# A change to a kernel

A Trainium2 kernel in raw Bass. Each change is traced through the code before it is run; then its result is given, and at the end why.

## The inputs

From the reference program:

~~~python
D_MODEL = 2048
BATCH = 1
SEQ = 512
DEPTH = 1
DEC_BATCH = 8
DEC_SEQ = 1
PAST_LEN = 4096
PAGE_SIZE = 128
N_GROUPS = 4
G_WIDTH = D_MODEL // N_GROUPS
A_CONV = 3
RET_HEADS = 4
RET_DK = G_WIDTH // RET_HEADS
RET_DV = G_WIDTH // RET_HEADS
RET_CHUNK = 128
ROPE_BASE = 10000.0
RWKV_HEAD = 64
RWKV_HEADS = G_WIDTH // RWKV_HEAD
W_LORA = 64
A_LORA = 64
G_LORA = 128
SHIFT_W = 3 * G_WIDTH + W_LORA + A_LORA + G_LORA
RWKV_GN_EPS = 64e-5
D_CONV = 31
N_MEM = 256
XA_HEADS = 4
XA_HD = D_MODEL // XA_HEADS
D_FF = 4 * D_MODEL
A_COLS = 3 * G_WIDTH
B_COLS = 4 * G_WIDTH
C_COLS = SHIFT_W
D_COLS = 2 * G_WIDTH
P_IN = A_COLS + B_COLS + C_COLS + D_COLS
EPS = 1e-6
kernel_name = 'hybrid_parallel_groups_decoder_step'
~~~

The reference program's inputs, by name, type and shape:

~~~text
x_prompt: float32 [1, 512, 2048]
x_sample: float32 [8, 1, 2048]
mem_prompt: float32 [1, 256, 2048]
state_conv_a: float32 [1, 8, 2, 512]
state_ret: float32 [1, 8, 4, 128, 128]
state_shift: float32 [1, 8, 1792]
state_wkv: float32 [1, 8, 8, 64, 64]
state_conv_d: float32 [1, 8, 30, 512]
cache_mem_k: float32 [1, 8, 256, 4, 512]
cache_mem_v: float32 [1, 8, 256, 4, 512]
g_mix: float32 [1, 2048]
w_in: float32 [1, 2048, 6400]
conv_a_w: float32 [1, 3, 512]
mu_c: float32 [1, 1792]
w0: float32 [1, 512]
w2: float32 [1, 64, 512]
a0: float32 [1, 512]
a2: float32 [1, 64, 512]
g2: float32 [1, 128, 512]
k_k: float32 [1, 512]
k_a: float32 [1, 512]
r_k: float32 [1, 512]
lnx_g: float32 [1, 512]
lnx_b: float32 [1, 512]
conv_d_w: float32 [1, 31, 512]
conv_d_b: float32 [1, 512]
ln_d_g: float32 [1, 512]
ln_d_b: float32 [1, 512]
w_out: float32 [1, 2048, 2048]
g_xa: float32 [1, 2048]
g_mem: float32 [1, 2048]
wq_x: float32 [1, 2048, 2048]
wk_x: float32 [1, 2048, 2048]
wv_x: float32 [1, 2048, 2048]
wo_x: float32 [1, 2048, 2048]
g_mlp: float32 [1, 2048]
w_up: float32 [1, 2048, 8192]
w_down: float32 [1, 8192, 2048]
g_final: float32 [2048]
~~~

## The kernel

This version passes the check below. Parts that the changes do not touch are left out, as marked.

~~~python
from contextlib import ExitStack
import numpy as np
import concourse.bass as bass
from concourse import mybir
F32 = mybir.dt.float32
F32R = mybir.dt.float32r
ACT = mybir.ActivationFunctionType
ALU = mybir.AluOpType
AX = mybir.AxisListType.X
P = 128
DM = 2048
KT = DM // P
# ... lines 13 to 15 left out
H2 = T // 2
# ... lines 17 to 31 left out
FB = 8
# ... lines 33 to 37 left out
U_O = U_Q + 2 * KT
U_MLP = U_O + 2 * KT
QT = FT // 2
UPG = FB * QT
DQ = KT // 4
GROUPS = UPG + FB * DQ
SEVEN = 7
# ... lines 45 to 117 left out
OFF_Y = W_COLS - KT * T
# ... lines 119 to 130 left out
def program(nc, A, O):
    ctx = ExitStack()
    with ctx:
        sems = {}
        def S(name):
            if name not in sems:
                sems[name] = ctx.enter_context(nc.semaphore(name))
            return sems[name]
# ... lines 139 to 160 left out
        with nc.sbuf_tensor("work", [P, W_COLS], F32) as work:
            pass
        with ExitStack() as over_work:
            xs = [over_work.enter_context(nc.sbuf_tensor(f"xs{p}", [P, 2, UK, H2], F32R)) for p in range(SEVEN)]
        with nc.sbuf_tensor("ub", [P, 2, SEVEN, 2, QT, H2], F32R) as ub:
# ... lines 166 to 169 left out
        with nc.sbuf_tensor("ul", [P, 2, 8, H2], F32R) as ul, nc.sbuf_tensor("uh", [P, 2, SEVEN, H2], F32R) as uh:
# ... lines 171 to 173 left out
        sb("after", [P, 2 * FT * T - 2 * KT * NM])
# ... lines 175 to 179 left out
        ud = nc.dram_tensor("u_scratch", [FB, P, SEVEN, 2, QT, H2], F32, kind="Internal").ap()
        def wk(off, *dims):
            n = int(np.prod(dims))
            v = work[:, off:off + n]
            if len(dims) == 2:
                v = v.rearrange("p (a b) -> p a b", a=dims[0])
            if len(dims) == 3:
                v = v.rearrange("p (a b c) -> p a b c", a=dims[0], b=dims[1])
            if len(dims) == 4:
                v = v.rearrange("p (a b c d) -> p a b c d", a=dims[0], b=dims[1], c=dims[2])
            return v
# ... lines 191 to 210 left out
        hi_ready, lo_ready, unit_done, evac = S("hi_ready"), S("lo_ready"), S("unit_done"), S("evac")
# ... lines 212 to 478 left out
        def b_act(act, h, step):
# ... lines 480 to 485 left out
            if step == 5:
                act.wait_ge(S("ret_loaded"), 16 * (h + 1))
                nc.scalar.activation(b_st, b_st, ACT.Copy, scale=gam[h]).then_inc(copies, 1)
# ... lines 489 to 672 left out
        def evict(dve, n):
            dve.wait_ge(unit_done, 2 * n + U_IN + 2)
# ... lines 675 to 742 left out
        def c_act(act, lane):
            act.wait_ge(S("a_u"), 1 + 2 * GT)
            act.wait_ge(unit_done, U_OUT)
# ... lines 746 to 753 left out
            for n in range(2):
                act.wait_ge(S("c_turned"), n + 1)
                nc.scalar.activation(cs_T[:, 16 * n:16 * n + 16, :], w_banks[1][:, 2 * n:2 * n + 2, :].rearrange("p q (b j) -> p (q b) j", b=8),
                                     ACT.Copy).then_inc(S("c_t"), 1)
# ... lines 758 to 763 left out
            def main(i, z, step):
# ... lines 765 to 770 left out
                if step == 1:
                    act.wait_ge(products, nth(BY_PE, i, "bk"))
                    nc.scalar.activation(w_nat[z][:, 0:2, :, :], quarter(z, 0), ACT.Copy).then_inc(copies, 1)
                for l in range(1, LEVELS):
                    if step == 2 * l + 1:
                        act.wait_ge(products, nth(BY_PE, i, f"W{l}"))
                        nc.scalar.activation(w_W[z], quarter(z, 0, 0), ACT.Copy).then_inc(copies, 1)
                if step == 12:
                    act.wait_ge(products, nth(BY_PE, i, "rhs"))
                    nc.scalar.activation(w_Y[z], quarter(z, 1, 0), ACT.Copy).then_inc(copies, 1)
                if step == 13:
                    act.wait_ge(products, nth(BY_PE, i, "sol"))
                    nc.scalar.activation(w_UD[z][:, 0, :, :], quarter(z, 0, 0), ACT.Copy, scale=-1.0).then_inc(copies, 1)
# ... lines 784 to 949 left out
        def c_dve(dve, lane):
            V = nc.vector
            dve.wait_ge(unit_done, U_OUT)
# ... lines 953 to 1261 left out
        def dve_out(dve, h):
            for d in range(HT):
                dve.wait_ge(S("t_o"), h * HT + d + 1)
                nc.vector.tensor_copy(Y[:, h * HT + d, 0:NP], mp[:, d % 2, :]).then_inc(S("t_out"), 1)
        def dve_sample_norm(dve, lane, h):
            V = nc.vector
            dve.wait_ge(S("cache_used"), piece("k", h, 7) + 1)
            lane.done(V.tensor_reduce(s_m[:, 0:1], mp[:, 3, 0:NM], AX, ALU.max))
            lane.tell(V.tensor_scalar(s_m[:, 1:2], s_m[:, 0:1], -XA_SCALE, None, ALU.mult), S("s_bias"), h + 1)
            dve.wait_ge(S("s_exp"), h + 1)
            lane.done(V.reciprocal(s_m[:, 2:3], s_m[:, 2:3]))
            lane.tell(V.tensor_scalar(s_r, s_r, s_m[:, 2:3], None, ALU.mult), S("s_norm"), h + 1)
        def dve_sample_probs(dve, lane, h):
            dve.wait_ge(S("s_tr"), h + 1)
            cols = mp[:, 3, NM:2 * NM].rearrange("p (m j r) -> p m j r", m=2, j=4)
            lane.done(nc.vector.tensor_copy(p_s[:, :, 0:4, 0], cols[:, :, :, 0]))
            lane.tell(nc.vector.tensor_copy(p_s[:, :, 4:8, 1], cols[:, :, :, 1]), S("s_p"), h + 1)
        def dve_rows(dve, lane, h):
            dve.wait_ge(S("cache_used"), piece("v", h, 7) + 1)
            lane.tell(nc.vector.tensor_copy(o_r, mp[:, 2, :]), S("s_rows"), h + 1)
        def dve_attn(dve, lane, step):
            h, j = step // PH, step % PH
            if j == 0:
                if h:
                    dve_spread_q(dve, lane, h)
                    dve_back(dve, lane, h - 1)
                dve_norm(dve, lane, h)
            if j == 2:
                dve_probs(dve, h)
            if j == 3:
                dve_out(dve, h)
                dve_sample_norm(dve, lane, h)
            if j == 4:
                dve_sample_probs(dve, lane, h)
            if j == 7:
                dve_rows(dve, lane, h)
        R = Y
        G4 = wk(OFF_X, KT, T)
        g_half = tuple(tuple(G4[:, UK * k:UK * k + UK, H2 * t:H2 * t + H2] for t in range(2)) for k in range(2))
        t_new, t_two, t_three, t_four = (wk(4160 * p + 2080, UK, H2) for p in (2, 1, 3, 6))
        tail_rows = xs[5][:, :, :, :].rearrange("p a k t -> p (a k t)").rearrange("p (k b t) -> p k b t", k=UK, b=2)
        xs_hi = [xs[p][:, 0, :, :] for p in XPOS]
        xs_lo = [xs[p][:, 1, :, :] for p in XPOS]
        xs_hi[5], xs_lo[5] = tail_rows[:, :, 1, :], tail_rows[:, :, 0, :]
        xs_from = (g_half[0][0], t_new, t_two, t_three, g_half[1][1], g_half[1][0], t_four)
        F = wk(OFF_Y, 2, 8, H2)
        rsw = wk(OFF_Y + 7800, 2, H2)
        u2 = wk(29120, 2, H2)
        w_c = wk(29640, H2)
        D = wk(OFF_Y, KT * T).rearrange("p (d q m t n) -> p d q m t n", d=DQ, q=2, m=2, t=2)
        acc_f, rstd_f = wk(0, 2, H2), wk(T, 2, H2)
        sq_f = wk(2 * T, 2, 2, 2 * H2)
        sq_l = wk(6 * T, 2, 2, 2, H2)
        s_f = wk(10 * T, 2, T)
        u_landed = [S(f"u_landed{b}") for b in range(2)]
        u_first = [S(f"u_first{c}") for c in range(4)]
        landed_sem = raw_landed + [S("raw4_landed")]
        landed_base = [16 * (U_MLP // RING)] * RING + [0]
        T_O = 2 * KT + IN_T + 2 * KT
        m_evac = S("m_evac")
        EV_UP = ("u2", "w", "c22", "cross")
        EV_DOWN = ("w", "u2", "du", "c22", "c_fin", "a_fin", "d_fin")
        def ev(g, what):
# ... lines 1325 to 1330 stand in the diff
            return raw4[:, :] if r % DEEP == RING else raw[:, r % DEEP, :]
        def sums_of(n):
            return sums4[:, :] if n % DEEP == RING else sums[:, n % DEEP, :]
        def lo_of(n):
            return lo4[:, :] if n % DEEP == RING else lo[:, n % DEEP, :]
        def hi_of(n):
            return hi[:, n % RING, :]
        A11, A21, A22, A12 = range(4)
        RAW_OF = {0: A11, 5: A12, 6: A22}
        def source(n):
            g, i = n // SEVEN, n % SEVEN
            return raw_of(4 * g + RAW_OF[i]) if i in RAW_OF else sums_of(n)
        def landed(eng, g, a):
            r = 4 * g + a
            eng.wait_ge(landed_sem[r % DEEP], landed_base[r % DEEP] + 16 * (r // DEEP + 1))
        def low_slot_free(eng, n):
            if n >= DEEP:
                eng.wait_ge(unit_done, U_MLP + n - DEEP + 1)
            elif n == RING:
                eng.wait_ge(unit_done, U_O + 4)
            else:
                eng.wait_ge(unit_done, U_MLP + n - RING + 1)
        def pa(z):
            return gp[:, 0, z, 0:H2]
        def pb(z):
            return gp[:, 1, z, 0:H2]
        def pc_(z):
            return mp[:, 2 * z, 0:H2]
        def pd(z):
            return mp[:, 2 * z + 1, 0:H2]
        two_a, two_b = gp[:, 0, :, 0:H2], gp[:, 1, :, 0:H2]
        two_c, two_d = mp[:, 0:2, 0:H2], mp[:, 2:4, 0:H2]
        block = ctx.enter_context(nc.Block())
        @block.sync
        def _(sp):
            def load(w, n, u, s):
                sp.wait_ge(hi_ready, u - (RING - 1))
                sp.wait_ge(lo_ready, u - (RING - 1))
                sp.dma_start(raw[:, s, :], w[bass.ds(n, 1)].rearrange("a p n -> (a p) n")).then_inc(raw_landed[s], 16)
            def spill(c):
                sp.wait_ge(evac, 2 * KT + IN_T + 4 * c + 6)
                sp.dma_start(xt[:, 4 * c:4 * c + 4, :], X[:, 4 * c:4 * c + 4, :]).then_inc(S(f"x_spilled{c}"), 16)
            def spill_again(c):
                sp.wait_ge(evac, T_O + 4 * c + 6)
                sp.dma_start(xt[:, 4 * c:4 * c + 4, :], R[:, 4 * c:4 * c + 4, :]).then_inc(S(f"x_spilled{c}"), 16)
            for s in range(RING):
                if s in (1, 2):
                    sp.wait_ge(S(f"mem_loaded{2 * s - 2}"), 16)
                sp.dma_start(raw[:, s, :], A["w_k"][s]).then_inc(raw_landed[s], 16)
            for name, u0, first in (("w_k", U_KV, 1), ("w_v", U_KV + 2 * KT, 0), ("w_in", U_IN, 0), ("w_out", U_OUT, 0)):
                for i in range(first, A[name].shape[0] // RING):
                    for s in range(RING):
                        n = i * RING + s
                        if name == "w_out" and n in (16, 24):
                            spill(n // 8 - 2)
                        if name == "w_k" and n % 2 == 0 and n <= 10:
                            c = n // 2 - 2
                            sp.dma_start(X[:, 4 * c:4 * c + 4, :], A["x_t"][:, 4 * c:4 * c + 4, :]).then_inc(S(f"x_loaded{c}"), 16)
                        if name == "w_k" and n == 14:
                            for const, t in (("swap", swap), ("blk", blk), ("eye2", eye2), ("m_lt", m_lt),
                                             ("m_le", m_le), ("m_lv", m_lv), ("notfirst", notfirst)):
                                c, w = CST[const]
                                sp.dma_start(t[:, :], A["consts"][:, c:c + w]).then_inc(S("const_loaded"), 16)
                        load(A[name], 2 * SLOTS[n // 2] + n % 2 if name == "w_in" else n, n + u0, s)
            for w in range(4 * KT):
                if w == 0:
                    spill(2)
                if w == 6:
                    spill(3)
                if w == 8:
                    sp.wait_ge(S("xl"), KT + at("xl", "o"))
                    sp.wait_ge(S("ss"), 3)
                    for c in range(4):
                        sp.wait_ge(S(f"x_spilled{c}"), 16)
                    head_load(sp, 0)
                    head_load(sp, 1)
                if w == 13:
                    sp.wait_ge(S("s_q"), 1)
                if w == 20:
                    head_load(sp, 2)
                if w == 28:
                    head_load(sp, 3)
                if w >= 2 * KT + 14 and (w - 2 * KT - 14) % 8 == 0:
                    spill_again((w - 2 * KT - 14) // 8)
                for n in range(16 * 4):
                    step = n // 16 * PH + (n % 16 // 2 if n % 16 < 8 else 5 + (n % 8) // 3)
                    if w == min(step + 13, 2 * KT + 4):
                        cache_load(sp, n)
                load(A["w_q" if w < 2 * KT else "w_o"], w % (2 * KT), U_Q + w, w % RING)
            for g in range(GROUPS):
                for a in (A11, A21, A22, A12):
                    r = 4 * g + a
                    if r == 5:
                        spill_again(3)
                    if r < RING:
                        sp.wait_ge(lo_ready, U_MLP - RING + r + 1)
                    elif r == RING:
                        sp.wait_ge(unit_done, U_O + 4)
                    elif a == A11:
                        sp.wait_ge(S("m_lo"), SEVEN * (g - 2) + 6)
                    elif a == A12:
                        sp.wait_ge(S("m_lo"), SEVEN * (g - 1) + 7)
                    else:
                        sp.wait_ge(S("m_sum"), 4 * (g - 1) + 3)
                    if g < UPG:
                        n = 2 * ((g // QT) * FT + g % QT + (QT if a in (A21, A22) else 0)) + (a in (A12, A22))
                        src = A["w_up"][n:n + 1].rearrange("a p n -> (a p) n")
                        dst = raw_of(r)
                    else:
                        f, dq = (g - UPG) // DQ, (g - UPG) % DQ
                        n = f * KT + 4 * dq + (a in (A21, A22))
                        c0 = 512 * (a in (A12, A22))
                        src = A["w_down"][n:n + 3:2, :, c0:c0 + 512].rearrange("a p n -> p a n")
                        dst = raw_of(r).rearrange("p (a n) -> p a n", a=2)
                    sp.dma_start(dst, src).then_inc(landed_sem[r % DEEP], 16)
        @block.gpsimd
        def _(pool):
            pool.wait_ge(lo_ready, RING)
            for i in range(1, U_MLP // RING):
                for s in range(RING):
                    pool.wait_ge(hi_ready, i * RING + (s + 1))
                    nc.gpsimd.tensor_tensor(lo[:, s, :], raw[:, s, :], hi[:, s, :].bitcast(F32), ALU.subtract).then_inc(lo_ready, 1)
            def u_load(f, i):
                pool.dma_start(ub[:, f % 2, UPOS[i], :, :, :].bitcast(F32), ud[f, :, KIND[i], :, :, :]).then_inc(u_landed[f % 2] if f else u_first[i // 2], 16)
            for z in range(2):
                pool.wait_ge(S(f"u_stored{z}"), 64)
# ... lines 1457 to 1475 stand in the diff
                    pool.dma_start(D[:, dq, :, :, :, :].rearrange("p q m t n -> p (q m) (t n)"), xt[:, 4 * dq:4 * dq + 4, :],
                                   accum_op=ALU.add, max_dma_last_dim=4 * T).then_inc(S("x_added"), 16)
        @block.tensor
        def _(pe):
            def product(t, par, units, u, moving, cols, ready=None, base=0, then=None, each=None):
                pe.wait_ge(evac, t + 1)
                last_unit = len(units) - 1
                for q, (s, k0) in enumerate(units):
                    pe.wait_ge(lo_ready, u + (q + 1))
                    for kt in range(UK):
                        if ready is not None:
                            pe.wait_ge(ready, base + k0 + kt + 1)
                        wh = hi[:, s, kt * P:(kt + 1) * P]
                        wl = lo[:, s, kt * P:(kt + 1) * P]
                        xhi, xlo = moving(k0 + kt)
                        for h, (c0, c1) in enumerate(cols):
                            for w, m, a, b in ((wh, xhi, kt == 0 and q == 0, False), (wh, xlo, False, False),
                                               (wl, xhi, False, kt == UK - 1 and q == last_unit)):
                                last = nc.tensor.matmul(gp[:, par, h, 0:c1 - c0], w, m[:, c0:c1], start=a, stop=b)
                        if each:
                            each(k0 + kt)
                    last.then_inc(unit_done, 1)
                    if then:
                        then(q)
            def x_moving(k):
                return xh[:, k, :], xl[:, k, :]
            def m_moving(k):
                return mh[:, k, :], ml[:, k, :]
            def u_moving(k):
                return uh[:, k, :], ul[:, k, :]
            two = ((0, H2), (H2, T))
            def gemm_tile(name, n, t0, u0, moving=x_moving, cols=two, then=None, each=None):
                product(n + t0, n % 2, ((2 * (n % 2), 0), (2 * (n % 2) + 1, UK)), 2 * n + u0, moving, cols,
                        S("xl") if n == 0 else None, at("xl", name), then, each)
            def sum_squares(name, n, cols):
                pe.wait_ge(S("acc"), n + at("acc", name))
                for h, (c0, c1) in enumerate(cols):
                    last = nc.tensor.matmul(mp[:, h, 0:c1 - c0], ones[:, :], acc[:, c0:c1], start=True, stop=True)
                return last
            def turn_values(n):
                pe.wait_ge(evac, KT + n + 3)
                if n >= 2:
                    pe.wait_ge(S("v_turned"), n - 1)
                for m in range(2):
                    last = nc.tensor.transpose(mp[:, 2 + n % 2, m * P:(m + 1) * P], stg[:, n % 2, m * P:(m + 1) * P], ident[:, :])
                last.then_inc(S("v_tr"), 1)
            def part(n, q, kt0, kt1, base=None):
                s = 2 * n + q
                pe.wait_ge(lo_ready, U_O + s + 1)
                for kt in range(kt0, kt1):
                    k = q * UK + kt
                    if base is not None:
                        pe.wait_ge(S("xl"), base + k + 1)
                    for h, (c0, c1) in enumerate(two):
                        for w, m, a, b in ((hi, xh, k == 0, False), (hi, xl, False, False), (lo, xh, False, k == KT - 1)):
                            last = nc.tensor.matmul(gp[:, n, h, 0:H2], w[:, s, kt * P:(kt + 1) * P], m[:, k, c0:c1], start=a, stop=b)
                if n == 0 and q == 0:
                    last.then_inc(unit_done, 1)
                return last
            mem = ((0, NM),)
            def gram(k):
                for b in range(2):
                    rows = Mm[:, k, b * P:(b + 1) * P]
# ... lines 1539 to 1580 left out
            part(0, 1, UK // 2, UK, at("xl", "a")).then_inc(unit_done, 2)
            part(1, 1, UK // 2, UK).then_inc(unit_done, 1)
            for n in range(2, KT):
                gemm_tile("a", n, t0 + 2 * KT, U_O)
            def chain(g, i, bank, k0, nk, xhi, xlo, start):
                n = SEVEN * g + i
# ... lines 1587 to 1592 left out
            def seven_up(g):
                z = g % 2
                for i, bank in enumerate((pa(z), pc_(z), pb(z), pd(z), pc_(z), pa(z), pd(z))):
                    pe.wait_ge(S("m_lo"), SEVEN * g + i + 1)
                    if g == 0:
                        pe.wait_ge(S("xl"), at("xl", "m") + i + 1)
                    if i == 0 and g >= 2:
                        pe.wait_ge(S("m_a"), g - 1)
# ... lines 1601 to 1604 left out
                    if i == 1 and g >= 2:
                        pe.wait_ge(m_evac, ev(g - 2, "cross"))
                    if i == 2 and g >= 2:
                        pe.wait_ge(m_evac, ev(g - 2, "u2"))
                    if i == 4:
                        pe.wait_ge(m_evac, ev(g, "w"))
                    if i == 5:
                        pe.wait_ge(S("m_t"), g + 1)
                    if i == 6:
                        pe.wait_ge(m_evac, ev(g, "c22"))
                    chain(g, i, bank, 0, UK, xs_hi[i], xs_lo[i], i < 4).then_inc(unit_done, 1)
# ... lines 1616 to 1620 left out
            def seven_down(g):
                d = g - UPG
                f, dq = d // DQ, d % DQ
                for i, bank in enumerate((two_a, two_c, two_b, two_d, two_c, two_a, two_d)):
                    pe.wait_ge(S("m_lo"), SEVEN * g + i + 1)
                    if d == 0:
                        pe.wait_ge(u_first[i // 2], 32 if i < 6 else 16)
                    elif dq == 0 and i == 0:
                        pe.wait_ge(u_landed[f % 2], 16 * SEVEN * ((f + 1) // 2))
                    if i == 0:
                        pe.wait_ge(S("m_a"), UPG)
                        if d:
                            pe.wait_ge(m_evac, ev(g - 1, "a_fin"))
                    if i == 1:
                        pe.wait_ge(m_evac, ev(g - 1, "c_fin" if d else "cross"))
                    if i == 2:
                        pe.wait_ge(m_evac, ev(g - 1, "u2"))
                    if i == 3 and d:
                        pe.wait_ge(m_evac, ev(g - 1, "d_fin"))
                    if i == 4:
                        pe.wait_ge(m_evac, ev(g, "w"))
                    if i == 5:
                        pe.wait_ge(S("m_t"), g + 1)
                    if i == 6:
                        pe.wait_ge(m_evac, ev(g, "c22"))
                    for q in range(2):
                        last = chain(g, i, bank[:, q, :], QT * q, QT, ub[:, f % 2, UPOS[i], 0, :, :], ub[:, f % 2, UPOS[i], 1, :, :], i < 4)
                    last.then_inc(unit_done, 1)
            for g in range(UPG):
                seven_up(g)
            for g in range(UPG, GROUPS):
                seven_down(g)
            for h in (1, 0):
                pe.wait_ge(S("acc"), at("acc", "f") + 2 - h)
                if h == 1:
                    pe.wait_ge(m_evac, ev(GROUPS - 1, "c_fin"))
                nc.tensor.matmul(mp[:, h, 0:H2], ones[:, :], acc_f[:, h, :], start=True, stop=True).then_inc(S("ss"), 1)
        @block.scalar
        def _(act):
            lane = Lane(act, S("act_lane"))
            def split(i, ubase, s):
                act.wait_ge(raw_landed[s], i * 16 + 16 * (ubase // RING + 1))
                if not (isinstance(i, int) and ubase + RING * i < RING):
                    act.wait_ge(unit_done, i * RING + (ubase + s - (RING - 1)))
                nc.scalar.activation(hi[:, s, :], raw[:, s, :], ACT.Copy).then_inc(hi_ready, 1)
            def squares_and_hi(name, src, n, g, do_sq=True):
                for k in range(KT):
# ... lines 1668 to 1672 left out
                    nc.scalar.activation(xh[:, k, 0:n], src(k), ACT.Copy, scale=sc).then_inc(S("xh"), 1)
# ... lines 1674 to 1690 left out
            for k in range(KT):
                if k % 4 == 0:
                    act.wait_ge(S(f"mem_loaded{k // 4}"), 16)
                nc.scalar.activation(mh[:, k, :], Mm[:, k, :], ACT.Copy, scale=pr("g_mem", k)).then_inc(S("xh"), 1)
# ... lines 1695 to 1699 left out
            for n in range(2 * KT):
# ... lines 1701 to 1711 left out
                if n < KT:
# ... lines 1713 to 1716 left out
                    nc.scalar.activation(xh[:, n, :], X[:, n, :], ACT.Copy, scale=pr("g_mix", n)).then_inc(S("xh"), 1)
# ... lines 1718 to 1732 left out
            def hi_of_x(k, g):
                nc.scalar.activation(xh[:, k, :], X[:, k, :], ACT.Copy, scale=pr(g, k)).then_inc(S("xh"), 1)
            def residual(t0, u0, name, g, after):
                for n in range(KT):
# ... lines 1737 to 1739 left out
                    else:
                        act.wait_ge(unit_done, after - 1)
# ... lines 1742 to 1753 left out
            def hi_of_y(h):
                act.wait_ge(S("t_out"), HT * (h + 1))
                act.wait_ge(S("s_out"), h + 1)
                for k in range(h * HT, (h + 1) * HT):
                    nc.scalar.activation(xh[:, k, :], Y[:, k, :], ACT.Copy).then_inc(S("xh"), 1)
# ... lines 1759 to 1762 left out
            act.wait_ge(unit_done, U_O)
# ... lines 1764 to 1776 left out
            def m_hi(n):
                g, i = n // SEVEN, n % SEVEN
                if n >= SEVEN * GROUPS:
# ... lines 1780 to 1784 left out
                act.wait_ge(unit_done, U_MLP + n - RING + 1)
                nc.scalar.activation(hi_of(n), source(n), ACT.Copy).then_inc(hi_ready, 1)
            def x_hi(i):
                nc.scalar.activation(xs_hi[i], xs_from[i], ACT.Copy).then_inc(S("xh"), 1)
            def square_and_scale(n):
                act.wait_ge(evac, T_O + n + 3)
                nc.scalar.activation(G4[:, n, :], R[:, n, :], ACT.Copy, scale=pr("g_mlp", n)).then_inc(S("gs"), 1)
# ... lines 1792 to 1802 left out
            act.wait_ge(unit_done, U_O + 31)
# ... lines 1804 to 1813 left out
            def u_hi(g):
                act.wait_ge(S("m_usum"), 4 * g + 3)
                if g == 0:
                    act.wait_ge(S("x_spilled2"), 32)
                    act.wait_ge(S("x_spilled3"), 32)
                nc.scalar.activation(uh[:, g % 2, :, :], F[:, g % 2, 1:8, :], ACT.Copy).then_inc(S("m_uhi"), 1)
            def u_store(g):
                f, j, z = g // QT, g % QT, g % 2
                act.wait_ge(S("m_uhi"), g + 1)
                act.dma_start(ud[f, :, :, 0, j, :], uh[:, z, :, :].bitcast(F32)).then_inc(S(f"u_stored{z}"), 16)
                act.wait_ge(S("m_usum"), 4 * g + 4)
                act.dma_start(ud[f, :, :, 1, j, :], ul[:, z, 1:8, :].bitcast(F32)).then_inc(S(f"u_stored{z}"), 16)
            def first_copy(g):
                act.wait_ge(unit_done, U_MLP + SEVEN * g + 1)
                if g < UPG:
                    if g:
                        act.wait_ge(m_evac, ev(g - 1, "cross"))
                    nc.scalar.activation(u2[:, 0, :], pa(g % 2), ACT.Copy).then_inc(S("m_t"), 1)
                else:
                    act.wait_ge(m_evac, ev(g - 1, "cross" if g == UPG else "du"))
                    nc.scalar.activation(u2, two_a, ACT.Copy).then_inc(S("m_t"), 1)
            def last_copy(g):
                act.wait_ge(unit_done, U_MLP + SEVEN * g + 6)
                if g >= 2:
                    act.wait_ge(S(f"u_stored{g % 2}"), 32 * (g // 2))
                else:
                    act.wait_ge(S(f"x_spilled{g}"), 32)
                nc.scalar.activation(F[:, g % 2, 3, :], pa(g % 2), ACT.Copy).then_inc(S("m_a"), 1)
            act.wait_ge(S("xt"), 3)
            x_hi(2)
            m_hi(3)
            x_hi(3)
            first_copy(0)
            m_hi(4)
            act.wait_ge(S("xl"), at("xl", "m") + 1)
            x_hi(4)
            m_hi(5)
            act.wait_ge(S("xl"), at("xl", "m") + 5)
            x_hi(5)
            m_hi(6)
            act.wait_ge(S("xt"), 4)
            act.wait_ge(S("ss"), 4)
            act.wait_ge(S("x_spilled3"), 32)
            for h in range(2):
                nc.scalar.activation(rsw[:, 1 - h, :], mp[:, 2 + h, 0:H2], ACT.Sqrt, scale=1.0 / DM, bias=epst[:, 0:1]).then_inc(S("root"), 1)
            x_hi(6)
            for i in range(7, 9):
                m_hi(i)
            last_copy(0)
            m_hi(9)
            for g in range(1, GROUPS):
                n = SEVEN * g
                m_hi(n + 3)
                first_copy(g)
                m_hi(n + 4)
                if g <= UPG:
                    hid_square(g - 1)
                m_hi(n + 5)
                if g <= UPG:
                    u_hi(g - 1)
                m_hi(n + 6)
                m_hi(n + 7)
                if g <= UPG:
                    u_store(g - 1)
                m_hi(n + 8)
# ... lines 1879 to 1884 stand in the diff
                    if dq:
                        act.wait_ge(S("m_final"), dq)
                    nc.scalar.activation(sq_f, D[:, dq, :, :, :, :].rearrange("p q m t n -> p q m (t n)"), ACT.Square).then_inc(S("sq"), 1)
                    act.wait_ge(S("sq"), at("sq", "f") + dq + 1)
                    for k in range(4 * dq, 4 * dq + 4):
                        nc.scalar.activation(D_tile(k), D_tile(k), ACT.Copy, scale=pr("g_final", k)).then_inc(S("m_gf"), 1)
            last = DQ - 1
            for t, what in ((1, "c_fin"), (0, "d_fin")):
                act.wait_ge(m_evac, ev(GROUPS - 1, what))
                nc.scalar.activation(sq_l[:, t, :, :, :], D[:, last, :, :, t, :], ACT.Square).then_inc(S("sq"), 1)
                act.wait_ge(S("sq"), at("sq", "f") + DQ + 1 - t)
                for k in range(4 * last, KT):
                    nc.scalar.activation(D_tile(k)[:, H2 * t:H2 * t + H2], D_tile(k)[:, H2 * t:H2 * t + H2], ACT.Copy,
                                         scale=pr("g_final", k)).then_inc(S("m_gf"), 1)
                act.wait_ge(S("ss"), 6 - t)
                nc.scalar.activation(rstd_f[:, t, :], mp[:, t, 0:H2], ACT.Sqrt, scale=1.0 / DM, bias=epst[:, 0:1]).then_inc(S("root"), 1)
            for t in (1, 0):
                for c in range(4):
                    act.wait_ge(S("y_final"), 4 * (1 - t) + c + 1)
                    act.dma_start(O["y_t"][:, 4 * c:4 * c + 4, H2 * t:H2 * t + H2], D[:, c, :, :, t, :].rearrange("p q m n -> p (q m) n")).then_inc(S("y_stored"), 16)
            act.wait_ge(S("y_stored"), 128)
            act.wait_ge(S("stored0"), 16 * (2 * KT + 8) // 2 + 16)
            act.wait_ge(S("stored1"), 16 * (2 * KT + 8) // 2 + 16)
        @block.vector
        def _(dve):
            lane = Lane(dve, S("dve_lane"))
            nc.vector.memset(stg[:, 0, 0:1], 0.0).then_inc(evac, 2)
            nc.vector.memset(stg[:, 0, 1:2], 0.0).then_inc(S("stored0"), 16)
            nc.vector.memset(stg[:, 1, 0:1], 0.0).then_inc(S("stored1"), 16)
            dve.wait_ge(evac, 2)
            dve.wait_ge(S("stored0"), 16)
            dve.wait_ge(S("stored1"), 16)
            dve.wait_ge(S("prm_loaded"), 16)
            def accumulate(name, k, n):
                dve.wait_ge(S("sq"), (k + 1) + at("sq", name))
                dve.wait_ge(S("acc"), (k + 1) + at("acc", name))
                nc.vector.tensor_tensor(acc[:, 0:n], acc[:, 0:n], sq[:, k % 2, 0:n], ALU.add).then_inc(S("acc"), 1)
            def lows(name, src, n, g, do_sq=True):
                if do_sq:
                    nc.vector.memset(acc[:, 0:n], 0.0).then_inc(S("acc"), 1)
                for k in range(KT):
                    dve.wait_ge(S("xh"), (k + 1) + at("xh", name))
                    if g:
                        nc.vector.scalar_tensor_tensor(out=xl[:, k, 0:n], in0=src(k), scalar=pr(g, k), in1=xh[:, k, 0:n].bitcast(F32),
                                                       op0=ALU.mult, op1=ALU.subtract).then_inc(S("xl"), 1)
                    else:
                        nc.vector.tensor_tensor(xl[:, k, 0:n], src(k), xh[:, k, 0:n].bitcast(F32), ALU.subtract).then_inc(S("xl"), 1)
                    if do_sq:
                        accumulate(name, k, n)
            def invert(k, n, r):
                dve.wait_ge(S("root"), k)
                lane.done(nc.vector.reciprocal(r[:, 0:n], r[:, 0:n]))
            def stage_tile(n, t0, u0, cols, scale):
                s = n % 2
                dve.wait_ge(unit_done, 2 * n + u0 + 2)
                dve.wait_ge(S(f"stored{s}"), 16 * ((n + t0) // 2 + 1))
                if KT + 2 <= n + t0 < 2 * KT + 2:
                    dve.wait_ge(S("v_tr"), n + t0 - KT - 1)
                if cols == NM:
                    nc.vector.tensor_tensor(stg[:, s, 0:NM], gp[:, s, 0, 0:NM], scale[:, 0:NM], ALU.mult).then_inc(evac, 1)
                else:
                    nc.vector.tensor_tensor(halves(stg[:, s, :]), gphalf(s), halves(scale[:, :]), ALU.mult).then_inc(evac, 1)
            def turned(n):
# ... lines 1948 to 1993 left out
            def residual(u0, name, g, back=False):
                nc.vector.memset(acc[:, :], 0.0).then_inc(S("acc"), 1)
                for n in range(KT):
# ... lines 1997 to 1999 left out
                    dve.wait_ge(unit_done, 2 * n + (u0 + 2))
# ... lines 2001 to 2014 left out
            for n in range(KT):
                if n >= HT:
                    dve_attn(dve, lane, 2 * (n - HT))
                dve.wait_ge(unit_done, 2 * n + (U_Q + 2))
# ... lines 2019 to 2038 left out
            def add_residual(n):
                dve.wait_ge(unit_done, 2 * n + (U_O + 2))
# ... lines 2041 to 2044 left out
            def m_sum(g, i):
                n = SEVEN * g + i
# ... lines 2047 to 2049 left out
                if i == 1:
                    landed(dve, g, A21)
                    landed(dve, g, A22)
                    a, b, op = raw_of(4 * g + A21), raw_of(4 * g + A22), ALU.add
                if i == 2:
                    landed(dve, g, A11)
                    dve.wait_ge(S("m_sum"), 4 * g + 1)
                    a, b, op = sums_of(n - 1), raw_of(4 * g + A11), ALU.subtract
                if i == 3:
                    a, b, op = raw_of(4 * g + A21), raw_of(4 * g + A11), ALU.subtract
                if i == 4:
                    landed(dve, g, A12)
                    dve.wait_ge(S("m_sum"), 4 * g + 2)
                    a, b, op = sums_of(n - 2), raw_of(4 * g + A12), ALU.subtract
                V.tensor_tensor(sums_of(n), a, b, op).then_inc(S("m_sum"), 1)
            def m_low(n):
                if n >= SEVEN * GROUPS:
                    return
                if n % SEVEN in RAW_OF:
                    low_slot_free(dve, n)
                dve.wait_ge(hi_ready, U_MLP + n + 1)
                V.tensor_tensor(lo_of(n), source(n), hi_of(n).bitcast(F32), ALU.subtract).then_inc(S("m_lo"), 1)
            def x_low(i):
                dve.wait_ge(S("xh"), at("xh", "m") + i + 1)
                V.tensor_tensor(xs_lo[i], xs_from[i], xs_hi[i].bitcast(F32), ALU.subtract).then_inc(S("xl"), 1)
            def u_two(g):
                z = g % 2
                dve.wait_ge(unit_done, U_MLP + SEVEN * g + 3)
                dve.wait_ge(S("m_t"), g + 1)
                V.tensor_tensor(u2[:, 0, :], pb(z), u2[:, 0, :], ALU.add).then_inc(m_evac, 1)
                dve.wait_ge(m_evac, ev(g, "u2"))
                V.tensor_tensor(w_c, u2[:, 0, :], pc_(z), ALU.subtract).then_inc(m_evac, 1)
            def c_22(g):
                z = g % 2
                dve.wait_ge(unit_done, U_MLP + SEVEN * g + 4)
                dve.wait_ge(m_evac, ev(g, "w"))
                if g >= 2:
                    dve.wait_ge(S(f"u_stored{z}"), 32 * (g // 2))
                if g < 2:
                    dve.wait_ge(S(f"x_spilled{g}"), 32)
                V.tensor_tensor(F[:, z, 2, :], w_c, pd(z), ALU.subtract).then_inc(m_evac, 1)
            def c_cross(g):
                z = g % 2
                dve.wait_ge(unit_done, U_MLP + SEVEN * g + 7)
                V.tensor_tensor(F[:, z, 0:2, :], u2[:, 0:1, :].broadcast_to([P, 2, H2]), mp[:, 2 * z:2 * z + 2, 0:H2],
                                ALU.subtract).then_inc(m_evac, 1)
            def relu_scale(g):
                z = g % 2
                dve.wait_ge(m_evac, ev(g, "cross"))
                dve.wait_ge(S("m_a"), g + 1)
                f4 = F[:, z, 0:4, :].rearrange("p (a b) n -> p a (b n)", a=2)
                V.scalar_tensor_tensor(out=f4, in0=f4, scalar=0.0, in1=rsw.rearrange("p b n -> p (b n)").unsqueeze(1).broadcast_to([P, 2, T]),
                                       op0=ALU.max, op1=ALU.mult).then_inc(S("m_relu"), 1)
            def u_sums(g):
                z = g % 2
                dve.wait_ge(S("m_sq"), g + 1)
                V.tensor_tensor(F[:, z, 4:6, :], F[:, z, 2:4, :], F[:, z, 0:1, :].broadcast_to([P, 2, H2]), ALU.subtract).then_inc(S("m_usum"), 1)
                dve.wait_ge(S("m_usum"), 4 * g + 1)
                V.tensor_tensor(F[:, z, 6, :], F[:, z, 5, :], F[:, z, 2, :], ALU.add).then_inc(S("m_usum"), 1)
                dve.wait_ge(S("m_usum"), 4 * g + 2)
                V.tensor_tensor(F[:, z, 7, :], F[:, z, 6, :], F[:, z, 1, :], ALU.subtract).then_inc(S("m_usum"), 1)
            def u_low(g):
                z = g % 2
# ... lines 2113 to 2125 stand in the diff
                    dve.wait_ge(S("x_added"), 16 * (g - UPG - DQ + 1))
                if g >= UPG + DQ:
                    dve.wait_ge(m_evac, ev(g - DQ, "c22"))
                V.tensor_tensor(D_part(g, 1, 1), D_part(g, 1, 1), two_c, ALU.subtract).then_inc(m_evac, 1)
            def d_u2(g):
                dve.wait_ge(unit_done, U_MLP + SEVEN * g + 3)
                dve.wait_ge(S("m_t"), g + 1)
                V.tensor_tensor(u2, two_b, u2, ALU.add).then_inc(m_evac, 1)
                dve.wait_ge(m_evac, ev(g, "u2"))
# ... lines 2135 to 2141 stand in the diff
                dve.wait_ge(m_evac, ev(g, "du"))
                V.tensor_tensor(D_part(g, 1, 1), D_part(g, 1, 1), two_d, ALU.subtract).then_inc(m_evac, 1)
            def c_fin(g):
                dve.wait_ge(unit_done, U_MLP + SEVEN * g + 5)
                dve.wait_ge(m_evac, ev(g, "du"))
                V.tensor_tensor(D_part(g, 0, 1), D_part(g, 0, 1), two_c, ALU.subtract).then_inc(m_evac, 1)
            def a_fin(g):
                dve.wait_ge(unit_done, U_MLP + SEVEN * g + 6)
                if g >= UPG + DQ:
                    dve.wait_ge(m_evac, ev(g - DQ, "a_fin"))
                V.tensor_tensor(D_part(g, 0, 0), D_part(g, 0, 0), two_a, ALU.add).then_inc(m_evac, 1)
            def add_squares(dq):
                dve.wait_ge(S("sq"), at("sq", "f") + dq + 1)
                lane.tell(V.tensor_tensor(s_f, sq_f[:, 0, :, :], sq_f[:, 1, :, :], ALU.add), S("m_final"), dq + 1)
                both = acc_f.rearrange("p t n -> p (t n)")
                if dq == 0:
                    lane.done(V.tensor_tensor(both, s_f[:, 0, :], s_f[:, 1, :], ALU.add))
                    return
                lane.done(V.tensor_tensor(s_f[:, 0, :], s_f[:, 0, :], s_f[:, 1, :], ALU.add))
                lane.done(V.tensor_tensor(both, both, s_f[:, 0, :], ALU.add))
            def add_half(t):
                dve.wait_ge(S("sq"), at("sq", "f") + DQ + 1 - t)
                s2 = s_f[:, t, :].rearrange("p (m n) -> p m n", m=2)
                lane.done(V.tensor_tensor(s2, sq_l[:, t, 0, :, :], sq_l[:, t, 1, :, :], ALU.add))
                lane.done(V.tensor_tensor(s2[:, 0, :], s2[:, 0, :], s2[:, 1, :], ALU.add))
                V.tensor_tensor(acc_f[:, t, :], acc_f[:, t, :], s2[:, 0, :], ALU.add).then_inc(S("acc"), 1)
            def finish_half(t):
                dve.wait_ge(S("root"), 7 - t)
                lane.done(V.reciprocal(rstd_f[:, t, :], rstd_f[:, t, :]))
                for c in range(DQ):
                    dve.wait_ge(S("m_gf"), 4 * (c + 1) if c < DQ - 1 else 4 * DQ + 4 * (1 - t))
                    rows = D[:, c, :, :, t, :].rearrange("p q m n -> p (q m) n")
                    V.tensor_tensor(rows, rows, rstd_f[:, t:t + 1, :].broadcast_to([P, 4, H2]), ALU.mult).then_inc(S("y_final"), 1)
            for n in range(KT - 1):
                add_residual(n)
                accumulate("m", n, T)
            m_sum(0, 1)
            m_low(0)
            dve.wait_ge(S("gs"), UK)
            dve.wait_ge(unit_done, U_O + 31)
            V.tensor_tensor(t_new, g_half[0][0], g_half[0][1], ALU.subtract).then_inc(S("xt"), 1)
            x_low(0)
            m_sum(0, 2)
            x_low(1)
            m_low(1)
            add_residual(KT - 1)
            dve.wait_ge(S("gs"), KT)
            V.tensor_tensor(t_three, g_half[1][1], g_half[0][1], ALU.subtract).then_inc(S("xt"), 1)
            dve.wait_ge(S("xt"), 2)
            V.tensor_tensor(t_two, t_three, g_half[0][0], ALU.add).then_inc(S("xt"), 1)
            dve.wait_ge(S("xt"), 3)
            V.tensor_tensor(t_four, t_two, g_half[1][0], ALU.subtract).then_inc(S("xt"), 1)
            m_sum(0, 3)
            m_sum(0, 4)
            m_low(2)
            x_low(2)
            accumulate("m", KT - 1, T)
            m_low(3)
            x_low(3)
            m_low(4)
            x_low(4)
            u_two(0)
            m_low(5)
# ... lines 2205 to 2215 left out
            for g in range(1, UPG):
                n = SEVEN * g
# ... lines 2218 to 2234 left out
            for g in range(UPG, GROUPS):
                n = SEVEN * g
                if g == UPG:
# ... lines 2238 to 2240 left out
                else:
                    d_fin(g - 1)
# ... lines 2243 to 2247 left out
                if g == UPG:
# ... lines 2249 to 2252 left out
                if g == UPG:
# ... lines 2254 to 2260 left out
                if g == GROUPS - 1:
                    add_squares(DQ - 2)
# ... lines 2263 to 2265 left out
                if g > GROUPS - DQ and g < GROUPS - 1:
                    add_squares(g - 1 - (GROUPS - DQ))
            d_fin(GROUPS - 1)
# ... lines 2269 to 2271 left out
_COLS = {"A": (0, 1536), "B": (1536, 3584), "C": (3584, 5376), "D": (5376, 6400)}
# ... lines 2273 to 2340 left out
~~~

## The check

Each version is built for the chip and then run in the instruction-level simulator with its race detector on. The run must end, and the outputs must be finite and agree with the reference within bounds. A version can fail by a data race, a semaphore race, a deadlock, NaN or inf, wrong values, a read of memory that it has not written, or a refusal by the build. The simulator fills memory that was never written with NaN and refuses most reads of bytes that still belong to an earlier tile. The race detector takes semaphore waits and drains, with what follows from them, as order. Queue order serves between TensorE's matmuls and transposes, except in the row-tile case below; on another engine it does not order a compute instruction's write after an earlier compute instruction's read, whatever the distance. It also counts as data races, when nothing orders them, two engines on one PSUM bank and 32-partition quadrant, reads included; two matmuls from different row tiles of one tiling mode into one bank and quadrant; and two Pool instructions in which different Q7 cores both read or both write the same 16 partitions, the cores being counted from each operand's start partition. A wait on an engine's compute instruction covers its earlier compute instructions. Most reads of SBUF or PSUM bytes last written under another tensor's name are refused, padding included.

## Change 1, to the kernel above

~~~diff
--- before.py
+++ after.py
@@ -1325,6 +1325,7 @@
             if g < UPG:
                 return len(EV_UP) * g + EV_UP.index(what) + 1
             return len(EV_UP) * UPG + len(EV_DOWN) * (g - UPG) + EV_DOWN.index(what) + 1
+        D_first = wk(27040, 2, 2, 2, H2)
         def D_tile(k):
             return D[:, k // 4, k % 4 // 2, k % 2, :, :].rearrange("p t n -> p (t n)")
         def raw_of(r):
@@ -1457,19 +1458,24 @@
             for i in range(SEVEN):
                 pool.wait_ge(unit_done, U_MLP + SEVEN * (UPG - 1) + i // 2 + 1)
                 u_load(0, i)
-            for dq in range(DQ):
-                pool.wait_ge(S("u_stored0"), 32 * (UPG // 2))
-                if dq:
-                    pool.wait_ge(S("u_stored1"), 32 * (UPG // 2))
+            pool.wait_ge(unit_done, U_MLP + SEVEN * UPG)
+            nc.gpsimd.memset(D_first, 0.0).then_inc(S("m_zero"), 1)
+            pool.wait_ge(S("u_stored0"), 32 * (UPG // 2))
+            pool.wait_ge(S("u_stored1"), 32 * (UPG // 2))
+            for dq in range(1, DQ):
                 nc.gpsimd.memset(D[:, dq, :, :, :, :], 0.0).then_inc(S("m_zero"), 1)
             for g in range(UPG, GROUPS - DQ):
                 f, dq = (g - UPG) // DQ + 1, (g - UPG) % DQ
                 pool.wait_ge(unit_done, U_MLP + SEVEN * g)
+                if g == UPG + DQ - 1:
+                    pool.wait_ge(S("m_a"), UPG + 1)
                 for i in range(2 * dq, min(2 * dq + 2, SEVEN)):
                     u_load(f, i)
                 if UPG < g <= UPG + DQ:
                     dq = g - UPG - 1
                     pool.wait_ge(m_evac, ev(UPG + dq, "d_fin"))
+                if dq == 0:
+                    pool.wait_ge(S("m_a"), UPG + 1)
                     pool.wait_ge(S(f"x_spilled{dq}"), 32)
                     if dq:
                         pool.wait_ge(S("x_added"), 16 * dq)
@@ -1879,6 +1885,10 @@
                 if g < UPG:
                     last_copy(g)
                 m_hi(n + 9)
+                if g == UPG + 1:
+                    act.wait_ge(S("u_stored0"), 32 * (UPG // 2))
+                    act.wait_ge(m_evac, ev(UPG, "d_fin"))
+                    nc.scalar.activation(D[:, 0, :, :, :, :], D_first, ACT.Copy).then_inc(S("m_a"), 1)
                 if g > GROUPS - DQ:
                     dq = g - 1 - (GROUPS - DQ)
                     act.wait_ge(m_evac, ev(g - 1, "d_fin"))
@@ -2113,13 +2123,15 @@
                 dve.wait_ge(S("m_uhi"), g + 1)
                 V.tensor_tensor(ul[:, z, 1:8, :], F[:, z, 1:8, :], uh[:, z, :, :].bitcast(F32), ALU.subtract).then_inc(S("m_usum"), 1)
             def D_part(g, m, t):
-                return D[:, (g - UPG) % DQ, :, m, t, :]
+                return D_first[:, :, m, t, :] if g == UPG else D[:, (g - UPG) % DQ, :, m, t, :]
             def d_fin(g):
                 dve.wait_ge(unit_done, U_MLP + SEVEN * g + 7)
                 dve.wait_ge(m_evac, ev(g, "du"))
                 V.tensor_tensor(D_part(g, 1, 0), D_part(g, 1, 0), two_d, ALU.subtract).then_inc(m_evac, 1)
             def c_mid(g):
                 dve.wait_ge(unit_done, U_MLP + SEVEN * g + 2)
+                if g == UPG + DQ:
+                    dve.wait_ge(S("m_a"), UPG + 1)
                 if g < UPG + DQ:
                     dve.wait_ge(S("m_zero"), g - UPG + 1)
                 elif g < UPG + 2 * DQ:
@@ -2135,7 +2147,7 @@
                 dve.wait_ge(m_evac, ev(g, "w"))
                 if g >= UPG + DQ:
                     dve.wait_ge(m_evac, ev(g - DQ, "d_fin"))
-                three = D[:, (g - UPG) % DQ, :, :, :, :].rearrange("p q m t n -> p q (m t) n")[:, :, 1:4, :]
+                three = (D_first if g == UPG else D[:, (g - UPG) % DQ, :, :, :, :]).rearrange("p q m t n -> p q (m t) n")[:, :, 1:4, :]
                 V.tensor_tensor(three, three, u2.unsqueeze(2).broadcast_to([P, 2, 3, H2]), ALU.add).then_inc(m_evac, 1)
             def d_mid(g):
                 dve.wait_ge(unit_done, U_MLP + SEVEN * g + 4)
~~~

### Trace

1. The diff, hunk by hunk:
 - A new view `D_first = wk(27040, 2, 2, 2, H2)` of `work`.
 - Pool: `D_first` is zeroed first, then D[1..3], all on `m_zero`. A new `m_a` wait comes before `u_load(1, 6)`. A new `if dq == 0:` stands before the `x_spilled`/`x_added`/accumulating-DMA lines.
 - ACT: at `g == UPG+1`, `D_first` is copied into D[0] and `m_a` is incremented.
 - DVE: `D_part` and `three` use `D_first` for `g == UPG`. `c_mid` at `g == UPG+DQ` also waits for `m_a >= UPG+1`.

2. Geometry. `wk(4160*p + 2080, UK, H2)` with UK = 8 fits H2 = 260, T = 520. `D_first` has 2·2·2·260 = 2080 columns, 27040 to 29120, and ends where `u2` begins. `t_four` is `wk(4160*6+2080, ...)`, the same columns, which is the low half of xs[6] if the xs tensors lie at the start of work. For `ub`, [2, 7, 2, 4, 260] is 29120 columns. If it lies there too, buffer 1, position 6 begins at 14560 + 6·2080 = 27040. So `D_first` replaces that ub piece and xs[6]'s low half. The line that gives UPOS is left out.

3. Does the memset of `D_first` meet late readers of xs[6]? Pool runs `pool.wait_ge(unit_done, U_MLP + SEVEN * UPG)`, and the last up chain of group UPG-1 is unit U_MLP + 7·UPG. PE's reads follow `x_low(6)` through `xl`, which follows `x_hi(6)` through `xh`. The wait closes it. The memset writes under the name "work" and the later reads use that name too.

4. `m_zero` counts: value 1 is `D_first`, then 2, 3, 4 are D[1..3]. `c_mid(g)` waits for `g - UPG + 1`: 1 at UPG, 2 at UPG+1, 4 at UPG+3. They match, and all increments come from Pool in order. D[1..3] are zeroed only after both `u_stored` semaphores reach 32·16 = 512, so F and `rsw` are finished with.

5. ACT's copy. `last_copy` gives UPG increments of `m_a` for groups 0 to UPG-1, so the copy makes UPG+1. Its operands are SBUF fp32 on both sides, which ScalarE handles. D[0] is F[:, 0], whose last readers are complete once `u_stored0` is at 512. `ev(UPG, "d_fin")` is the last evacuation of group UPG, so `D_first` is final. Can this wait hang? The preceding `m_hi(n + 9)` waits on units of group UPG+1 past i = 3 (with RING = 4), and PE's chain i = 3 there had itself waited for `ev(UPG, "d_fin")`. The wait is therefore already met, and no cycle arises.

6. Shapes: `D_first[:, :, m, t, :]` is [P, 2, 260], like the old D slice. `three` becomes [P, 2, 3, 260] either way. No mismatch.

7. Pool's second loop, by indentation. After the change the body reads: `if UPG < g <= UPG + DQ:` with only `dq = ...` and the `m_evac` wait beneath it; then at the same level `if dq == 0:`, beneath which stand the `m_a` wait, `x_spilled{dq}`, `if dq:` and the accumulating `pool.dma_start(D[:, dq, ...], xt[...], accum_op=ALU.add)`. The four x additions are thus now conditioned on `dq == 0` alone, and the outer `dq` is `(g - UPG) % DQ`, DQ = 4.

8. Trips of that loop by hand:
 - g = UPG: outer dq = 0, the first `if` is false, the second true. Pool waits for `m_a >= UPG+1`, then `x_spilled0`, then issues D[0] += xt[0:4]; `x_added` goes to 16.
 - g = UPG+1: `dq = 0` again from the first `if`. D[0] += xt[0:4] is issued a second time.
 - g = UPG+2, +3, +4: dq = 1, 2, 3, so no DMA. D[1], D[2], D[3] never get their residual.
 - g = UPG+5 to +7: outer dq = 1 to 3, nothing.
 - g = UPG+8: outer dq = 0, a third addition to D[0], and so on every fourth group.

9. Does the new `m_a` wait stall Pool for ever at g = UPG? ACT's copy needs PE through most of group UPG+1. Group UPG uses ub buffer 0, all seven pieces of which were issued earlier, and the `m_zero` memsets are also before this loop. ACT reaches the copy, so Pool goes on.

10. Are the two additions to D[0] ordered? Between the DMA at g = UPG and the one at g = UPG+1 Pool runs `unit_done >= U_MLP + 7(UPG+1)`, two `u_load` issues, `m_evac >= ev(UPG, "d_fin")`, `m_a >= UPG+1` and `x_spilled0 >= 32`. None of these follows from the first DMA's completion. The one guard, `if dq: pool.wait_ge(S("x_added"), 16 * dq)`, is skipped because dq is 0. The Trainium skill's DMA page says that DMAs through the same engine are not ordered, and that an accumulating DMA beside another access of the same bytes must wait for the earlier one's semaphore. Both read and write all of D[0], so the two accesses conflict without order on every schedule.

11. Further consequences. `c_mid(UPG+4)` waits for `x_added >= 16`. Later, `c_mid(UPG+6)` waits for 16·3 = 48, but only 32 can arrive before Pool's g = UPG+8. That trip waits for the units of group UPG+7, and PE's chain i = 4 of group UPG+6 waits for `ev(g, "w")`, which is that `c_mid`. That is a cycle, so the run would also hang if it got so far. Had it ended, D[0] would hold the residual several times and D[1..3] none.

12. The remaining place: `u_load(1, 6)` at g = UPG+3 waits for `m_a >= UPG+1`, so if UPOS[6] is 6 the overwrite of `D_first` follows ACT's read. DVE's extra `m_a` wait at UPG+4 puts the copy into D[0] before `c_mid` touches it.

13. Weighing. The D_first move itself is consistent on the printed lines; the misplaced `if dq == 0:` is the fault. The unordered pair of accumulating DMAs on D[0] comes at Pool's trips UPG and UPG+1. The hang comes at UPG+6, and wrong values only after that. The forecast is a data race on D[0], with the deadlock second, should the detector let overlapping accumulations through.

Verdict before the run: it fails with a data race (chance of passing: 2 in 100).

### Result

The version failed with a data race.

~~~text
RaceCondition: Single-core race (core 0)
READ(work) without proper synchronization with prior op WRITE(work) that updates x_added to 16, but this READ only waited on x_added >= 0. Both are SDMA packets (numbered per (queue, engine) ring, over the whole run, in the order their producers registered them): prior is packets on SWDGE queue 0 (qPoolDynamic) engines 0,1,2,3,4,5,6,7,8,9,10,11,12,13,14,15 (#9 on engine 0); current is packets on SWDGE queue 0 (qPoolDynamic) engines 0,1,2,3,4,5,6,7,8,9,10,11,12,13,14,15 (#12 on engine 0): same ring (engine 0), but no packet from #9 up to (not including) #12 carries DMB, and a bit on the later p [cut]
Prior Instruction I-2048 :  PL DMACopy wait:S[x_spilled0]>=32 out=[dt.float32@work_set+30080:[[38400, 128], [520, 4], [1, 520]]] in=[dt.float32@x_scratch_set:[[8320, 128], [520, 4], [1, 520]]] queue=qPoolDynamic mode=Copy oob_is_err=True cce_op=AluOpType.add single_packet=False ant_dge_precooked=False  update:S[x_added]+=16
Current Instruction I-2055 :  PL DMACopy wait:S[x_spilled0]>=32 out=[dt.float32@work_set+30080:[[38400, 128], [520, 4], [1, 520]]] in=[dt.float32@x_scratch_set:[[8320, 128], [520, 4], [1, 520]]] queue=qPoolDynamic mode=Copy oob_is_err=True cce_op=AluOpType.add single_packet=False ant_dge_precooked=False  update:S[x_added]+=16
~~~

## Trying a fix

Steps 7, 8 and 10 found this: I-2048 and I-2055 both add into `work_set+30080`, which is `D[0]`; the current one waited for `x_added >= 0`. A repair must return the additions to `if UPG < g <= UPG + DQ:`, leaving only the `m_a` wait under `dq == 0`.

~~~diff
--- before.py
+++ after.py
@@ -1475,6 +1475,6 @@
                     dq = g - UPG - 1
                     pool.wait_ge(m_evac, ev(UPG + dq, "d_fin"))
-                if dq == 0:
-                    pool.wait_ge(S("m_a"), UPG + 1)
+                    if dq == 0:
+                        pool.wait_ge(S("m_a"), UPG + 1)
                     pool.wait_ge(S(f"x_spilled{dq}"), 32)
                     if dq:
~~~

Trips UPG+1 to UPG+4 now add to D[0] to D[3] once each, chained by `x_added`, so the counts 16 to 64 in `c_mid` match. The first addition follows ACT's copy through `m_a`, and that copy needs nothing from Pool's later trips. What remains is placement: an early `u_load` could reach `D_first` if UPOS, left out, puts piece 0 to 3 at position 6. The wait at UPG+3 makes piece 6 likely, so a pass is expected. Chance of passing: 88 in 100.

The patched version passed the check.

The run confirms that the additions, nested again, end without a race, a hang or wrong values; the patched version was not run on a chip. It cures the fault and gives up no part of the change. The forecast's worry about UPOS rests on left-out lines, and the pass settles it only as far as the check goes. The `m_a` waits at UPG+3 and in `c_mid` now repeat the one at trip UPG+1; they are harmless, and no other place needs mending.

## Why change 1 failed

The rule that decides is in the Trainium skill's DMA page: a shared queue does not order a DMA's read after an earlier DMA's write, and an accumulate reads its destination, so the second addition has to come after the first one's completion semaphore. Before the change the outer `if` let dq be 0 in one trip alone, so skipping the `x_added` guard there was safe. A chip is harmed too: an accumulate overlapping another can lose its write, and the residual is misapplied in any order (not run).

The trace in hindsight. The forecast was right. Step 7 read the indentation and step 10 found the unguarded pair; the result settles that pair and the doubled DMA of step 8.

Steps 2, 3, 5 and 12 lean on left-out lines, UPOS and RING among them. The pass of the patched version supports them only as far as that check goes.

Step 11's hang recounts: `c_mid` at UPG+6 needs 16·3 = 48, while two DMAs give 32 before trip UPG+8. It was not run. The patched version does not have it, nor the repeated residual: four DMAs bring `x_added` to 64, each after the first waiting for the one before.

To carry over. When a new `if` is inserted above existing lines of a nested block, read which condition now governs those lines and run the loop variable through its trips. An accumulating DMA on bytes that an earlier DMA writes must be ordered after the earlier one's completion, for instance by a wait on its full completion count or on something that follows from it.
